# A change to a kernel

A Trainium2 kernel in Tile for eight cores. Each change is traced through the code before it is run; then its result is given, and at the end why.

## The reference

~~~python
import math
import jax, jax.numpy as jnp
from jax import lax
import numpy as np
D_MODEL = 2048
BATCH = 1
SEQ = 256
DEPTH = 1
MEM_LEN = 256
D_ATTN = D_MODEL // 2
D_POOL = D_MODEL - D_ATTN
DIFF_HEAD_DIM = 128
N_DIFF_HEADS = D_ATTN // (2 * DIFF_HEAD_DIM)
D_IN = 3 * D_ATTN + D_POOL
POOL_WINDOWS = (2, 4, 8, 16)
N_POOL_GROUPS = len(POOL_WINDOWS)
POOL_GROUP_DIM = D_POOL // N_POOL_GROUPS
N_XATTN_HEADS = 4
XATTN_HEAD_DIM = D_MODEL // N_XATTN_HEADS
D_FF = -(-8 * D_MODEL // (3 * 256)) * 256
Q_BLOCK = 128
EPS = 1e-6
NEG_INF = -1e30
kernel_name = "hymba_diffattn_pool_hybrid"
def _lambda_init(layer_idx):
    return 0.8 - 0.6 * math.exp(-0.3 * layer_idx)
def _rmsnorm(x, g):
    x32 = x.astype(jnp.float32)
    y = x32 * lax.rsqrt(jnp.mean(x32 * x32, axis=-1, keepdims=True) + EPS)
    return (y * g.astype(jnp.float32)).astype(x.dtype)
def _diff_attention(q, k, v, lam):
    B, S, H, _, d = q.shape
    nb = S // Q_BLOCK
    qh = q.transpose(0, 2, 3, 1, 4)
    kh = k.transpose(0, 2, 3, 1, 4)
    vh = v.transpose(0, 2, 1, 3)
    qb = qh.reshape(B, H, 2, nb, Q_BLOCK, d).transpose(3, 0, 1, 2, 4, 5)
    kpos = jnp.arange(S)
    scale = d ** -0.5
    def block(args):
        i, qi = args
        qpos = i * Q_BLOCK + jnp.arange(Q_BLOCK)
        s = jnp.einsum('bhmqd,bhmkd->bhmqk', qi, kh).astype(jnp.float32) * scale
        s = jnp.where(kpos[None, :] <= qpos[:, None], s, NEG_INF)
        p = jax.nn.softmax(s, axis=-1)
        wgt = p[:, :, 0] - lam * p[:, :, 1]
        return jnp.einsum('bhqk,bhkd->bhqd', wgt.astype(vh.dtype), vh)
    o = lax.map(block, (jnp.arange(nb), qb))
    return o.transpose(1, 0, 3, 2, 4).reshape(B, S, H, 2 * d)
def _multiscale_pool(u, w, scale):
    B, S, C = u.shape
    u32 = u.astype(jnp.float32)
    cs = jnp.concatenate([jnp.zeros((B, 1, C), jnp.float32), jnp.cumsum(u32, axis=1)], axis=1)
    csg = cs.reshape(B, S + 1, N_POOL_GROUPS, POOL_GROUP_DIM)
    ug = u32.reshape(B, S, N_POOL_GROUPS, POOL_GROUP_DIM)
    t = jnp.arange(S)
    outs = []
    for g, wl in enumerate(POOL_WINDOWS):
        upper = csg[:, 1:, g]
        lower = jnp.concatenate([jnp.zeros((B, wl - 1, POOL_GROUP_DIM), jnp.float32),
                                 csg[:, :S - wl + 1, g]], axis=1)
        cnt = jnp.minimum(t + 1, wl).astype(jnp.float32)[None, :, None]
        outs.append((upper - lower) / cnt - ug[:, :, g])
    pooled = jnp.stack(outs, axis=2).astype(u.dtype)
    mixed = jnp.einsum('bsgc,gcd->bsgd', pooled, w)
    return mixed.reshape(B, S, C) * scale
def _cross_attention(h, m, wq, wkv, wo):
    B, S, _ = h.shape
    M = m.shape[1]
    q = (h @ wq).reshape(B, S, N_XATTN_HEADS, XATTN_HEAD_DIM)
    kv = (m @ wkv).reshape(B, M, 2, N_XATTN_HEADS, XATTN_HEAD_DIM)
    k, v = kv[:, :, 0], kv[:, :, 1]
    s = jnp.einsum('bshd,bmhd->bhsm', q, k).astype(jnp.float32) * (XATTN_HEAD_DIM ** -0.5)
    p = jax.nn.softmax(s, axis=-1).astype(v.dtype)
    o = jnp.einsum('bhsm,bmhd->bshd', p, v).reshape(B, S, D_MODEL)
    return o @ wo
def _swiglu(h, w_gate, w_up, w_down):
    return (jax.nn.silu(h @ w_gate) * (h @ w_up)) @ w_down
def setup_float32(seed: int = 0) -> dict:
    key = jax.random.key(0)
    ks = jax.random.split(key, 24)
    def nrm(k, shape, s):
        return jax.random.normal(k, shape, jnp.float32) * s
    def gain(k, shape):
        return 1.0 + 0.02 * jax.random.normal(k, shape, jnp.float32)
    return {
        "x": nrm(ks[0], (BATCH, SEQ, D_MODEL), 1.0),
        "mem": nrm(ks[1], (BATCH, MEM_LEN, D_MODEL), 1.0),
        "norm_mix": gain(ks[2], (DEPTH, D_MODEL)),
        "w_in": nrm(ks[3], (DEPTH, D_MODEL, D_IN), D_MODEL ** -0.5),
        "lambda_q1": nrm(ks[4], (DEPTH, DIFF_HEAD_DIM), 0.1),
        "lambda_k1": nrm(ks[5], (DEPTH, DIFF_HEAD_DIM), 0.1),
        "lambda_q2": nrm(ks[6], (DEPTH, DIFF_HEAD_DIM), 0.1),
        "lambda_k2": nrm(ks[7], (DEPTH, DIFF_HEAD_DIM), 0.1),
        "subln": gain(ks[8], (DEPTH, 2 * DIFF_HEAD_DIM)),
        "pool_w": nrm(ks[9], (DEPTH, N_POOL_GROUPS, POOL_GROUP_DIM, POOL_GROUP_DIM), POOL_GROUP_DIM ** -0.5),
        "pool_scale": gain(ks[10], (DEPTH, D_POOL)),
        "w_o": nrm(ks[11], (DEPTH, D_MODEL, D_MODEL), D_MODEL ** -0.5),
        "norm_xattn": gain(ks[12], (DEPTH, D_MODEL)),
        "norm_mem": gain(ks[13], (DEPTH, D_MODEL)),
        "wq_x": nrm(ks[14], (DEPTH, D_MODEL, D_MODEL), D_MODEL ** -0.5),
        "wkv_x": nrm(ks[15], (DEPTH, D_MODEL, 2 * D_MODEL), D_MODEL ** -0.5),
        "wo_x": nrm(ks[16], (DEPTH, D_MODEL, D_MODEL), D_MODEL ** -0.5),
        "norm_ffn": gain(ks[17], (DEPTH, D_MODEL)),
        "w_gate": nrm(ks[18], (DEPTH, D_MODEL, D_FF), D_MODEL ** -0.5),
        "w_up": nrm(ks[19], (DEPTH, D_MODEL, D_FF), D_MODEL ** -0.5),
        "w_down": nrm(ks[20], (DEPTH, D_FF, D_MODEL), D_FF ** -0.5),
        "norm_final": gain(ks[21], (D_MODEL,)),
    }
def reference_float32(x, mem, norm_mix, w_in, lambda_q1, lambda_k1, lambda_q2, lambda_k2,
              subln, pool_w, pool_scale, w_o, norm_xattn, norm_mem, wq_x, wkv_x,
              wo_x, norm_ffn, w_gate, w_up, w_down, norm_final):
    B, S, _ = x.shape
    for l in range(DEPTH):
        lam_init = _lambda_init(l)
        h = _rmsnorm(x, norm_mix[l])
        proj = h @ w_in[l]
        q = proj[..., :D_ATTN].reshape(B, S, N_DIFF_HEADS, 2, DIFF_HEAD_DIM)
        k = proj[..., D_ATTN:2 * D_ATTN].reshape(B, S, N_DIFF_HEADS, 2, DIFF_HEAD_DIM)
        v = proj[..., 2 * D_ATTN:3 * D_ATTN].reshape(B, S, N_DIFF_HEADS, 2 * DIFF_HEAD_DIM)
        u = proj[..., 3 * D_ATTN:]
        lam = (jnp.exp(jnp.sum(lambda_q1[l].astype(jnp.float32) * lambda_k1[l].astype(jnp.float32)))
               - jnp.exp(jnp.sum(lambda_q2[l].astype(jnp.float32) * lambda_k2[l].astype(jnp.float32)))
               + lam_init)
        o_attn = _diff_attention(q, k, v, lam)
        o_attn = (_rmsnorm(o_attn, subln[l]) * (1.0 - lam_init)).reshape(B, S, D_ATTN)
        o_pool = _multiscale_pool(u, pool_w[l], pool_scale[l])
        x = x + jnp.concatenate([o_attn, o_pool], axis=-1) @ w_o[l]
        hx = _rmsnorm(x, norm_xattn[l])
        m = _rmsnorm(mem, norm_mem[l])
        x = x + _cross_attention(hx, m, wq_x[l], wkv_x[l], wo_x[l])
        hf = _rmsnorm(x, norm_ffn[l])
        x = x + _swiglu(hf, w_gate[l], w_up[l], w_down[l])
    return _rmsnorm(x, norm_final)
_drawn_inputs = setup_float32
def setup_float32(seed=0):
    import zlib
    import numpy as np
    out = dict(_drawn_inputs(seed))
    spreads = {}
    factors = {'norm_mix': 2.795,
     'lambda_q1': 7.738,
     'subln': 6.254,
     'pool_scale': 5.693,
     'norm_xattn': 8.0,
     'norm_mem': 8.0,
     'norm_ffn': 4.758,
     'norm_final': 2.764}
    for name, (base, spread) in spreads.items():
        noise = np.random.default_rng([zlib.crc32(name.encode()), seed]).standard_normal(out[name].shape)
        drawn = base * np.exp(spread * noise) if base else spread * noise
        out[name] = __import__('jax').numpy.asarray(drawn.astype(out[name].dtype))
    for name, factor in factors.items():
        out[name] = (out[name] * factor).astype(out[name].dtype)
    return out
def setup_inputs():
    return {k: jnp.asarray(v).astype(jnp.bfloat16) for k, v in setup_float32(0).items()}
def reference(**inputs):
    out = reference_float32(**{k: v.astype(jnp.float32) for k, v in inputs.items()})
    return jax.tree.map(lambda v: v.astype(jnp.bfloat16), out)
~~~

## The kernel

This version passes the check below. Parts that the changes do not touch are left out, as marked.

~~~python
import math
import numpy as np
import ml_dtypes
from concourse import mybir
import concourse.bass as bass
from concourse.libnrt import get_dma_mask_from_physical, logical_to_physical_core_id
GROUP = [list(range(8))]
EPS = 1e-6
ALL = ("core_a", "core_b", "hbm")
AF = mybir.ActivationFunctionType
OP = mybir.AluOpType
AX = mybir.AxisListType
ET = mybir.EngineType
def input_shard_spec():
    return {
        "x": (None, None, ALL),
        "mem": (None, None, ALL),
        "norm_mix": (None, ALL),
        "norm_mem": (None, ALL),
        "norm_xattn": (None, ALL),
        "norm_ffn": (None, ALL),
        "norm_final": (ALL,),
# ... lines 23 to 29 left out
def _consts():
# ... lines 31 to 33 left out
    for r in range(8):
# ... lines 35 to 37 left out
        for i in range(2):
# ... lines 39 to 44 left out
            A = np.where((s <= t) & (s > t - wl), 1.0 / cnt, 0.0) - (s == t)
            outh[r, :, i * 128:(i + 1) * 128] = A
        out[r, :, 256] = 1.0 - j
        out[r, :, 257] = j
    return out.astype(ml_dtypes.bfloat16), outh.astype(np.float16)
def kernel(tc, ins, outs):
    nc = tc.nc
    bf = mybir.dt.bfloat16
# ... lines 53 to 55 left out
    KB = 1024
# ... lines 57 to 59 left out
    with tc.sbuf_pool(name="sb", bufs=1) as sb, tc.psum_pool(name="ps", bufs=4) as pp:
        cur = [108 * KB]
        def at(off, shape, dt, name):
            return sb.tile(shape, dt, name=name, tag=name, offset=off)
        def new(shape, dt, name):
            n = 4 if dt == f32 else 2
            for s in shape[1:]:
                n *= s
            n = (n + 31) // 32 * 32
            t = at(cur[0], shape, dt, name)
            cur[0] += n
            assert cur[0] <= 200 * KB, (name, cur[0])
            return t
        def bank(dt=f32, tag="bk"):
            return pp.tile([128, 512 if dt == f32 else 1024], dt, name="bank", tag=tag)
        def acc():
            return bank(f32, "acc")
        xs = at(0, [128, 2, 256], bf, "xs")
        ms = at(1 * KB, [128, 2, 256], bf, "ms")
        XTt = [at(8 * KB, [128, 8, 128], hf, "XT00"), at(10 * KB, [128, 8, 128], hf, "XT01"), at(12 * KB, [128, 8, 256], hf, "XT1")]
        XT = [[XTt[0][:], XTt[1][:]], [XTt[2][:, :, 0:128], XTt[2][:, :, 128:256]]]
        MT = [at((24 + 4 * z) * KB, [128, 8, 256], hf, f"MT{z}") for z in range(2)]
        wi = at(32 * KB, [128, 2, 2, 8, 256], bf, "wi")
        wk = at(48 * KB, [128, 2, 8, 256], bf, "wk")
        wv = at(56 * KB, [128, 2, 8, 256], bf, "wv")
        wo = at(76 * KB, [128, 16, 256], bf, "wo")
        wq = at(84 * KB, [128, 16, 256], bf, "wq")
        wox = at(92 * KB, [128, 16, 256], bf, "wox")
        Exs = new([128, 8, 4], bf, "Exs")
        Ems = new([128, 8, 4], bf, "Ems")
        E1p = new([128, 8, 256], hf, "E1p")
        E1a = new([128, 8, 256], hf, "E1a")
        E2a = new([128, 8, 256], hf, "E2a")
        E2b = new([128, 8, 256], hf, "E2b")
        E2s = new([128, 8, 4], bf, "E2s")
        E3 = [[new([128, 8, 128], bf, f"E3{c}{s}") for s in range(2)] for c in range(2)]
        E4a = new([128, 8, 256], bf, "E4a")
        E4b = new([128, 8, 256], bf, "E4b")
        E4s = new([128, 8, 4], bf, "E4s")
        E5 = [new([128, 8, 256], bf, f"E5{i}") for i in range(5)] + [new([128, 8, 256], bf, "E55")]
        E6 = [new([128, 8, w], bf, f"E6{c}") for c, w in enumerate((258, 130, 130))]
        ORA = new([128, 2, 512], hf, "ORA")
        ORB = new([128, 2, 512], hf, "ORB")
        Kr = new([128, 2, 256], hf, "Kr")
        PTr = new([128, 2, 128], hf, "PTr")
        qR = new([128, 2, 128], hf, "qR")
        cst = new([128, 258], bf, "cst")
        idt = new([128, 128], bf, "idt")
        csth = new([128, 256], hf, "csth")
        idh = new([128, 128], hf, "idh")
        mask = cst[:, 0:256]
        ident = idt[:]
        Apool = csth[:, 0:128], csth[:, 128:256]
        identh = idh[:]
        grow = new([12, 128], bf, "grow")
        gmx = new([128, 4], bf, "gmx")
        gT = new([128, 48], f32, "gT")
        gF = new([128, 256], bf, "gF")
        pw = new([128, 2, 256], bf, "pw")
        ones = new([128, 128], f32, "ones")
        onesb = new([128, 128], bf, "onesb")
        o2048 = new([128, 1], bf, "o2048")
        small = new([128, 96], f32, "small")
        sqa = new([128, 256], bf, "sqa")
        sqd = new([128, 256], bf, "sqd")
        diag = new([128, 2, 128], f32, "diag")
# ... lines 126 to 129 left out
        sc = [0]
        def col(n=1):
            c = small[:, sc[0]:sc[0] + n]
            sc[0] += n
            return c
        SYNC = mybir.DependencyInfo(mybir.DependencyClass.Sync, mybir.DependencyReason.DATA)
        V, A, G, PE = nc.vector, nc.scalar, nc.gpsimd, nc.tensor
        recv = [*XTt, *MT, Exs, Ems, E1p, E1a, E2a, E2b, E2s, *E3[0], *E3[1], E4a, E4b, E4s, *E5, *E6, Kr, qR, PTr]
        x, mem = ins["x"], ins["mem"]
        wz = new([128, 256], bf, "wz")
        V.memset(onesb[:], 1.0)
        V.memset(wz[:], 0.0)
        G.affine_select(idt[:], onesb[:], [[1, 128]], OP.is_equal, 0.0, base=0, channel_multiplier=-1)
        nc.sync.dma_start(out=xs[:], in_=x[0].rearrange("(t p) f -> p t f", p=128))
        nc.scalar.dma_start(out=gmx[:, 0:2], in_=ins["norm_mix"][0].rearrange("(c p) -> p c", p=128))
        nc.scalar.dma_start(out=ms[:], in_=mem[0].rearrange("(t p) f -> p t f", p=128))
# ... lines 146 to 149 left out
        with tc.collective(replica_groups=GROUP, shared_outs=[t[:] for t in recv] + [ORA[:, 1, :], ORB[:, 1, :]], sems=37) as cc, \
                tc.manual_schedule():
            S = list(cc.sems)
            si = [0]
            L = S[36]
            sent = [0]
            def chip(arm):
                me = arm.logical % 8
                ph = [logical_to_physical_core_id(arm.logical - me + r, arm.node_id_4) for r in range(8)]
                return me, ph, [get_dma_mask_from_physical(ph[me], p) for p in ph]
            def mcast(dst, src):
                s = S[si[0]]
# ... lines 162 to 171 left out
                sent[0] += 16
                return lambda: cc.wait_inc(s, 64, acquire=[dst])
            def bcast(dst, src, pat="R p f -> S p R f"):
                s = S[si[0]]
                si[0] += 1
                inc = cc.remote_dma_broadcast_einops(dst, src, remote_sem=s, repeat=pat)
                return lambda: cc.wait_inc(s, inc, acquire=[dst])
            def pairx(parts):
                ws = []
                for _ in parts:
                    ws.append(S[si[0]])
                    si[0] += 1
                for arm in tc.SwitchCoreId([ET.Pool], n=128):
                    ph = logical_to_physical_core_id(arm.logical ^ 1, arm.node_id_4)
                    for s, (dst, src) in zip(ws, parts):
                        cc.remote_dma(dst, src, remote_sem=s, pid=ph % 8, routing_id=arm.pa.rid, dma_engine_mask=0xffff, local_sem=L)
                sent[0] += 16 * len(parts)
                return [lambda s=s, dst=dst: cc.wait_inc(s, 16, acquire=[dst]) for s, (dst, src) in zip(ws, parts)]
            def ld(out_, in_, after=None, eng=nc.sync):
                i = eng.dma_start(out=out_, in_=in_)
                if after is not None:
                    tc.add_manual_dep(getattr(i, "ins", i), getattr(after, "ins", after).name, SYNC, reason="pace")
                return i
            own = bass.ds(pid * 256, 256)
            A.preload_act_table_set("natural_log_exp_and_others")
            wiv = ins["w_in"][0].rearrange("(r z p) (s c) -> p r z s c", z=2, p=128, s=2)
            def ld_wi(z, s, q, after=None):
                ld(wi[:, z, s, 4 * q:4 * q + 4, :], wiv[:, 4 * q:4 * q + 4, z, s, bass.ds(j * 1024 + h * 256, 256)], after=after)
            wov = ins["w_o"][0].rearrange("(k p) c -> p k c", p=128)
            def ld_wo(q, n, after=None):
                ld(wo[:, 4 * q:4 * q + 4 * n, :], wov[:, 4 * q:4 * q + 4 * n, :], after=after)
            wqv = ins["wq_x"][0].rearrange("(r z p) c -> p r z c", p=128, z=2)
            wqt = wq[:].rearrange("p (r z) c -> p r z c", z=2)
            def ld_wq(z, r0, r1, after=None):
                ld(wqt[:, r0:r1, z, :], wqv[:, r0:r1, z, :], after=after)
            ld_wi(0, 0, 0)
            ld_wi(0, 0, 1)
            wkvv = ins["wkv_x"][0].rearrange("(r z p) (s c) -> p r z s c", z=2, p=128, s=2)
            def ld_kv(s, z, q, after=None):
                ld((wk, wv)[s][:, z, 4 * q:4 * q + 4, :], wkvv[:, 4 * q:4 * q + 4, z, s, own], after=after)
            def warm(n):
                b = bank()
                for _ in range(n):
                    PE.matmul(b[:, 0:256], wz[:, 0:128], wz[:], start=True, stop=True)
            warm(4)
            V.memset(ones[:], 1.0)
            V.tensor_copy(idh[:], idt[:])
            V.memset(o2048[:], 1.0 / 2048.0)
            epsc, epsd, l08 = col(1), col(1), col(1)
            V.memset(epsc, EPS)
            V.memset(epsd, EPS / 256.0)
            V.memset(l08, math.log(0.8))
            f0 = col(2)
            mhalf = col(1)
            V.memset(mhalf, -0.5)
            def rsqrt(o_, i_, by16=False, bias=0.0):
                A.activation(o_, i_, AF.Ln, bias=epsd if by16 else epsc, scale=1.0 / 256.0 if by16 else 1.0)
                return A.activation(o_, o_, AF.Exp, scale=-0.5, bias=bias)
            def part_sq(src):
                p = col(2)
                A.activation(sqa[:], src[:, 0, :], AF.Square, scale=2048.0 ** -0.5, accum_out=p[:, 0:1])
                V.scalar_tensor_tensor(sqd[:], src[:, 1, :], 1.0 / 2048.0, src[:, 1, :], OP.mult, OP.mult, accum_out=p[:, 1:2])
                return p
            def send_sq(p, Es, hl):
                V.tensor_copy(hl[:, 0:2], p)
                V.tensor_tensor(hl[:, 2:4], p, hl[:, 0:2], OP.subtract)
                return bcast(Es[:], hl[:])
            def rstd(E, by16):
                ss, rs = col(2), col(2)
                V.reduce_sum(ss, E[:].rearrange("p r (l t) -> p t l r", l=2), AX.XY)
                rsqrt(rs, ss, by16)
                return rs
            def rowb(rs, c=1.0, out_=None):
                for t in range(2):
                    V.tensor_scalar(diag[:, t, :], ident, rs[:, t:t + 1], None, OP.mult)
                b = bank()
                for t in range(2):
                    PE.matmul(b[:, t * 128:(t + 1) * 128], ones[:], diag[:, t, :], start=True, stop=True)
                A.activation((out_ or rsB)[:], b[:, 0:256], AF.Copy, scale=c)
            def xpose(src, z):
                b = bank(bf)
                for t in range(2):
                    PE.transpose(b[:, t * 128:(t + 1) * 128], src[:, t, z * 128:(z + 1) * 128], ident)
                return b
            xsT = new([128, 2, 2, 128], hf, "xsT")
            hlx = new([128, 4], bf, "hlx")
# ... lines 258 to 261 left out
            for z in range(2):
                b = xpose(xs, z)
                V.tensor_scalar(xsT[:, z, 0, :], b[:, 0:128], gT[:, z:z + 1], None, OP.mult)
                gi = A.activation(xsT[:, z, 1, :], b[:, 128:256], AF.Copy, scale=gT[:, z:z + 1])
                if z == 0:
                    for t in range(2):
# ... lines 268 to 270 left out
            wx.append(send_sq(part_sq(xs), Exs, hlx))
            ld_wi(1, 0, 0, after=gi)
            ld_wi(1, 0, 1)
            ld(cst[:], cdram[bass.ds(pid, 1), :, :].rearrange("a p f -> p (a f)"))
            for z in range(2):
                for q in range(2):
                    ld_wi(z, 1, q)
            ld(gmx[:, 2:4], ins["norm_mem"][0].rearrange("(c p) -> p c", p=128), eng=G)
            for i, n in enumerate(("lambda_q1", "lambda_q2", "lambda_k1", "lambda_k2")):
                ld(grow[8 + i:9 + i, :], ins[n][0:1, :], eng=G)
            for n, r in (("subln", 4), ("norm_xattn", 0), ("norm_ffn", 2)):
                ld(grow[r:r + 2, :], ins[n][0].rearrange("(a b) -> a b", b=128), eng=G)
            ld(grow[6:8, :], ins["pool_scale"][0, bass.ds(h * 256, 256)].rearrange("(a b) -> a b", b=128), eng=G)
            warm(6)
            bqk = [acc(), acc()]
            bvu = [acc(), acc()]
            def sp2(ap):
                return ap.rearrange("p (t f) -> p t f", f=128)
            def mm_qk(z, r0, r1, ts, ms_=(0, 1)):
                for t in ts:
                    for m in ms_:
                        for r in range(r0, r1):
                            PE.matmul(bqk[m][:, t * 128:(t + 1) * 128], wi[:, z, 0, r, m * 128:(m + 1) * 128], XT[z][t][:, r, :],
                                      start=z == 0 and r == 0 and t == 0, stop=z == 1 and r == 7 and t == 1)
            def mm_vu(z, r0, r1):
                for t in range(2):
                    for r in range(r0, r1):
                        PE.matmul(bvu[t][:, 0:256], XT[z][t][:, r, :], wi[:, z, 1, r, :], start=z == 0 and r == 0, stop=z == 1 and r == 7)
            for w in wx:
# ... lines 300 to 306 left out
            for m in range(2):
                mm_qk(1, 4, 8, (0, 1), (m,))
                gi = V.tensor_tensor(ORA[:, 0, m * 256:(m + 1) * 256], bqk[m][:, 0:256], rsB[:], OP.mult)
                if m == 0:
                    gi0 = gi
            (w_a,) = pairx([(ORA[:, 1, :], ORA[:, 0, :])])
            ld(csth[:], hdram[bass.ds(pid, 1), :, :].rearrange("a p f -> p (a f)"), after=gi0)
            ld(pw[:], ins["pool_w"][0, bass.ds(h, 1), :, :].rearrange("a (t p) f -> p (a t) f", p=128))
            for q in range(2):
                ld_kv(0, 0, q)
            ld_wo(2, 2)
            V.tensor_scalar(gT[:, 16:18], gmx[:, 2:4], 1.0 / 16.0, None, OP.mult)
            bmt = [xpose(ms, z) for z in range(2)]
            A.activation(msT[:, 0, :], bmt[0][:, 0:256], AF.Copy, scale=gT[:, 16:17])
            w_m0 = mcast(MT[0][:], msT[:, 0, :])
            V.tensor_scalar(msT[:, 1, :], bmt[1][:, 0:256], gT[:, 17:18], None, OP.mult)
# ... lines 323 to 327 left out
            P = at(100 * KB, [128, 2, 256], hf, "P")
            mx, sm, rc = col(2), col(2), col(2)
            oraf = ORA[:].rearrange("p a f -> p (a f)")
            orbf = ORB[:].rearrange("p a f -> p (a f)")
# ... lines 332 to 340 left out
            for m in range(2):
                V.reduce_max(mx[:, m:m + 1], bs[m][:, 0:256], AX.X, negate=True)
                A.activation(P[:, m, :], bs[m][:, 0:256], AF.Exp, bias=mx[:, m:m + 1], scale=1.0, accum_out=sm[:, m:m + 1])
            gp = bank(bf)
            PE.transpose(gp[:, 0:12], grow[:], ident[0:12, 0:12])
            V.tensor_copy(gT[:, 34:44], gp[:, 2:12])
            V.tensor_scalar(gT[:, 32:34], gp[:, 0:2], 1.0 / 16.0, None, OP.mult)
            ls, le, nlam = col(2), col(2), col(1)
            lsb = new([128, 4], bf, "lsb")
            V.tensor_tensor(ls, gT[:, 40:42], gT[:, 42:44], OP.mult)
            V.tensor_copy(lsb[:, 0:2], ls)
            V.tensor_tensor(lsb[:, 2:4], ls, lsb[:, 0:2], OP.subtract)
            rsm = rstd(Ems, True)
            mm_vu(1, 0, 4)
# ... lines 355 to 373 left out
            kvb = [acc() for _ in range(4)]
            def proj_k(z, r0, r1):
                for t in range(2):
                    for r in range(r0, r1):
                        PE.matmul(kvb[t][:, 0:256], wk[:, z, r, t * 128:(t + 1) * 128], MT[z][:, r, :], start=z == 0 and r == 0, stop=z == 1 and r == 7)
            def proj_v(z, r0, r1):
                for r in range(r0, r1):
                    for t in range(2):
                        PE.matmul(kvb[2 + t][:, 0:256], MT[z][:, r, t * 128:(t + 1) * 128], wv[:, z, r, :], start=z == 0 and r == 0, stop=z == 1 and r == 7)
# ... lines 383 to 433 left out
            def ssqs(sq_, hl, Es):
                bq2 = bank()
                for t in range(2):
                    for c in range(2):
                        PE.matmul(bq2[:, t:t + 1], sq_[:, c, t * 128:(t + 1) * 128], o2048[:], start=c == 0, stop=c == 1)
                V.tensor_copy(hl[:, 0:2], bq2[:, 0:2])
                gi = V.tensor_tensor(hl[:, 2:4], bq2[:, 0:2], hl[:, 0:2], OP.subtract)
                return bcast(Es[:], hl[:]), gi
# ... lines 442 to 445 left out
            def p2(ct, att, hs):
                E, k0 = (E1av, 0) if att else (E1pv, 8)
                for hh in hs:
                    for d in range(2):
                        PE.matmul(bb[ct][:, 0:256], wo[:, k0 + 2 * hh + d, ct * 128:(ct + 1) * 128], E[:, 4 * hh + d:4 * hh + d + 3:2, :],
                                  start=False, stop=att == 1 and hh == 3 and d == 1)
# ... lines 452 to 467 left out
            proj_k(1, 0, 4)
            w, gi = ssqs(sq2, hl2, E2s)
            ws.append(w)
            for ct in range(2):
                A.copy(x1[:, ct, :], bb[ct][:, 0:256])
                V.tensor_scalar(x1g[:, ct, :], x1[:, ct, :], gT[:, 34 + ct:35 + ct], None, OP.mult)
            for w in ws:
                w()
            ld_wq(1, 4, 8, after=gM_)
            ld_kv(0, 1, 1, after=gi)
            for q in range(2):
                ld_kv(1, 0, q, after=gi)
            woxv = ins["wo_x"][0].rearrange("(r z p) c -> p r z c", p=128, z=2)
            woxt = wox[:].rearrange("p (r z) c -> p r z c", z=2)
            def ld_wox(q, after=None):
                ld(woxt[:, :, q, :], woxv[:, :, q, :], after=after)
            qL = at(16 * KB, [128, 2, 128], hf, "qL")
            qS = new([128, 2, 128], hf, "qS")
            qb = [bank() for _ in range(2)]
            for c, E in enumerate((E2a, E2b)):
                for r in range(8):
                    for d in range(2):
                        PE.matmul(qb[d][:, 0:256], wq[:, 2 * r + c, d * 128:(d + 1) * 128], E[:, r, 0:256],
                                  start=c == 0 and r == 0, stop=c == 1 and r == 7)
            for d in range(2):
                gi = V.tensor_copy(qS[:, d, :], qb[d][:, bass.ds(jo * 128, 128)])
                A.copy(qL[:, d, :], qb[d][:, bass.ds(j * 128, 128)])
            (w_q,) = pairx([(qR[:], qS[:])])
# ... lines 496 to 499 left out
            for t in range(2):
                gi = V.tensor_tensor(Ko[:, t, :], kvb[t][:, 0:256], rsBm[:], OP.mult)
            ld_wox(0, after=gi)
            ld_wox(1)
            (w_k,) = pairx([(Kr[:], Ko[:])])
            rs2 = rstd(E2s, True)
            scl, scl2 = col(1), col(1)
            V.tensor_scalar(scl, rs2[:, 0:1], f0[:, 0:1], 512.0 ** -0.5, OP.mult, OP.mult)
            V.tensor_scalar(scl2, rs2[:, 1:2], f0[:, 1:2], 512.0 ** -0.5, OP.mult, OP.mult)
            V.tensor_tensor(scl, scl, scl2, OP.add)
            proj_v(0, 0, 6)
            w_k()
# ... lines 512 to 514 left out
            uv = ins["w_up"][0].rearrange("(r z p) c -> p r z c", p=128, z=2)
            def ld_gu(i, k, up, r0, r1, after=None):
                c0, c1 = ((0, 256), (256, 704))[i]
                ld(gu[i][:, up, :, :].rearrange("p (r z) c -> p r z c", z=2)[:, r0:r1, k, :], (uv if up else gv)[:, r0:r1, k, c0:c1], after=after)
            bS = bank()
            for d in range(4):
                kk = Ko[:, d, :] if d < 2 else Kr[:, d - 2, :]
                qq = qL[:, d, :] if d < 2 else qR[:, d - 2, :]
                PE.matmul(bS[:, 0:256], qq, kk, start=d == 0, stop=d == 3)
            mx2, sm2 = col(1), col(1)
            V.reduce_max(mx2, bS[:, 0:256], AX.X)
            V.tensor_scalar(mx2, mx2, scl, -1.0, OP.mult, OP.mult)
            px = at(18 * KB, [128, 256], hf, "px")
            pn = at(18 * KB + 512, [128, 256], hf, "pn")
            A.activation(px[:], bS[:, 0:256], AF.Exp, bias=mx2, scale=scl, accum_out=sm2)
            V.reciprocal(sm2, sm2)
            V.tensor_scalar(pn[:], px[:], sm2, None, OP.mult)
# ... lines 532 to 536 left out
            pT = new([128, 2, 128], hf, "pT")
            gi = V.tensor_copy(pT[:], sp2(bt3[:, 0:256]))
            (w_p,) = pairx([(PTr[:], pT[:])])
            ld_gu(0, 0, 0, 0, 4, after=gi)
            proj_v(1, 5, 8)
            Vo = new([128, 2, 256], hf, "Vo")
            A.activation(Vo[:, 0, :], kvb[2][:, 0:256], AF.Copy, scale=rsm[:, 0:1])
            V.tensor_scalar(Vo[:, 1, :], kvb[3][:, 0:256], rsm[:, 1:2], None, OP.mult)
            M3 = at(20 * KB, [128, 2, 2, 128], bf, "M3")
            b3 = [[bank(), bank()] for _ in range(2)]
            ws = []
            for s, pt in ((0, pT), (1, PTr)):
                if s == 1:
                    w_p()
                for c in range(2):
# ... lines 552 to 555 left out
                    else:
                        gi = A.copy(M3[:, c, s, :], b3[s][c][:, 0:128])
                    ws.append(bcast(E3[c][s][:], M3[:, c, s, :]))
            for w in ws:
                w()
            ld_gu(0, 0, 0, 4, 8, after=gi)
            ld_gu(0, 1, 0, 0, 4)
            x2 = at(84 * KB, [128, 2, 256], f32, "x2")
# ... lines 564 to 567 left out
            b4 = [bank(), bank()]
            for n, (c, s, ct) in enumerate(((0, 0, 0), (0, 0, 1), (1, 0, 0), (0, 1, 0), (1, 1, 0), (1, 0, 1), (0, 1, 1), (1, 1, 1))):
                for r in range(8):
                    cs = (s + r) % 2 * 128
# ... lines 572 to 574 left out
            for ct in range(2):
                gi = V.scalar_tensor_tensor(M4[:, ct, :], b4[ct][:, 0:256], gT[:, 34 + ct:35 + ct], x1g[:, ct, :], OP.mult, OP.add)
                ws.append(bcast((E4a, E4b)[ct][:], M4[:, ct, :]))
            for ct in range(2):
                V.tensor_tensor(x2[:, ct, :], b4[ct][:, 0:256], x1[:, ct, :], OP.add)
                A.activation(sq2[:, ct, :], x2[:, ct, :], AF.Square)
            for w in ws:
                w()
            ld_gu(0, 1, 0, 4, 8, after=gi)
            for q in range(2):
                ld_gu(0, 0, 1, 4 * q, 4 * q + 4)
            E4 = (E4a, E4b)
            gs = at(24 * KB, [128, 3, 256], f32, "gs")
            us = at(27 * KB, [128, 2, 256], f32, "us")
            sg = at(29 * KB, [128, 3, 256], f32, "sg")
            hid = at(88 * KB, [128, 6, 256], bf, "hid")
            def gated(i, bg, n=128):
                V.tensor_tensor(gs[0:n, i % 3, :], bg, rsB[0:n, :], OP.mult)
                A.activation(sg[0:n, i % 3, :], gs[0:n, i % 3, :], AF.Silu)
            def hidden(i, bu, n=128):
                V.tensor_tensor(us[0:n, i % 2, :], bu, rsB[128 - n:128, :], OP.mult)
                gi = V.tensor_tensor(hid[0:n, i, :], us[0:n, i % 2, :], sg[0:n, i % 3, :], OP.mult)
                (mcast if i < 2 else bcast)(E5[i][0:n, :, :], hid[0:n, i, :])()
                return gi
            def prj(b, ws_, c):
                for r in range(8):
                    PE.matmul(b[:, 0:256], ws_(2 * r + c), E4[c][:, r, 0:256], start=c == 0 and r == 0, stop=c == 1 and r == 7)
            def wsel(q, up, c0):
                return lambda k: (gu[0] if q == 0 else gu[1])[:, up, k, c0:c0 + 128]
            if True:
                if True:
                    bg, bu = [acc(), acc()], [acc(), acc()]
                    q = 0
                    prj(bg[0], wsel(q, 0, 0), 0)
                    w, gs_ = ssqs(sq2, hl4, E4s)
                    for ct in range(2):
                        A.copy(x2b[:, ct, :], x2[:, ct, :])
                    w()
                    ld_gu(0, 1, 1, 0, 8, after=gs_)
                    for up in range(2):
                        for k in range(2):
                            for rh in range(2):
                                ld_gu(1, k, up, 4 * rh, 4 * rh + 4)
                    wd = at(0, [128, 5, 8, 256], bf, "wd")
                    wdl = at(20 * KB, [128, 4, 256], bf, "wdl")
                    wdv = ins["w_down"][0].rearrange("(R f) c -> R f c", f=704)
                    for i in range(4):
                        ld(wd[:, i, :, :], wdv[:, i * 128:(i + 1) * 128, :].rearrange("R p c -> p R c"))
                    prj(bg[1], wsel(q, 0, 128), 0)
                    parts = [(0, 0, 256), (1, 0, 128), (1, 128, 256)]
                    by = [bank() for _ in parts]
                    for n, (t, c0, c1) in enumerate(parts):
                        for ct in range(c0 // 128, c1 // 128):
                            PE.matmul(by[n][:, ct * 128 - c0:(ct + 1) * 128 - c0], x2b[:, ct, t * 128:(t + 1) * 128], ident, start=ct * 128 == c0, stop=False)
                    for z in range(2):
                        prj(bg[z], wsel(q, 0, z * 128), 1)
            rs4 = rstd(E4s, False)
            for z in range(2):
                prj(bu[z], wsel(0, 1, z * 128), 0)
            rowb(rs4)
            A.preload_act_table_set("silu_and_others")
            for z in range(2):
                gated(z, bg[z][:, 0:256])
            for t in E6:
                V.memset(t[:], 0.0)
            for z in range(2):
                prj(bu[z], wsel(0, 1, z * 128), 1)
                hidden(z, bu[z][:, 0:256])
            gc = at(100 * KB, [128, 16, 128], bf, "gc")
            def gcpy(up, k):
                V.tensor_copy(gc[:, k::2, up * 64:(up + 1) * 64], gu[1][:, up, k::2, 384:448])
            bg = [acc(), acc(), acc()]
            for c in range(2):
                for z in range(3):
                    prj(bg[z], wsel(1, 0, z * 128), c)
                    if c == 1:
                        gated(2 + z, bg[z][:, 0:256])
            gcpy(0, 0)
            gcpy(0, 1)
            gcpy(1, 0)
            bu = []
            for c in range(2):
                for z in range(3):
                    if c == 0:
                        bu.append(acc())
                    prj(bu[z], wsel(1, 1, z * 128), c)
                    if c == 1:
                        if z == 0:
                            gcpy(1, 1)
                        gi = hidden(2 + z, bu[z][:, 0:256])
                        if z == 0:
                            ld(wd[:, 4, :, :], wdv[:, 512:640, :].rearrange("R p c -> p R c"), after=gi)
                            for two in range(2):
                                ld(wdl[64 * two:64 * two + 64, :, :], wdv[two::2, 640:704, :].rearrange("R p c -> p R c"))
                            ld(gF[:], ins["norm_final"][:].unsqueeze(0).to_broadcast([128, 256]))
            bl2 = acc()
            for c in range(2):
                prj(bl2, lambda k: gc[:, k, :], c)
            gated(5, bl2[0:64, 0:256], 64)
            hidden(5, bl2[64:128, 0:256], 64)
            A.preload_act_table_set("natural_log_exp_and_others")
            def down(n, i):
                t, c0, c1 = parts[n]
                for r in range(8 if i < 5 else 4):
                    w = wd[:, i, r, c0:c1] if i < 5 else wdl[:, r, c0:c1]
                    PE.matmul(by[n][:, 0:c1 - c0], E5[i][:, r if i < 5 else 2 * r, t * 128:(t + 1) * 128], w, start=False, stop=i == 5 and r == 3)
            for n, i in ((0, 0), (1, 0), (2, 0), (0, 1), (1, 1), (2, 1), (0, 2), (1, 2), (0, 3), (1, 3)):
                down(n, i)
            M6 = [at(82 * KB + 544 * n, [128, c1 - c0 + 2], bf, f"M6{n}") for n, (t, c0, c1) in enumerate(parts)]
            yo = at(92 * KB, [128, 2, 8, 256], bf, "yo")
            p6 = col(4)
            V.memset(M6[2][:, 129:130], 0.0)
            V.tensor_copy(E5[5][64:128, 0::2, :], E5[5][0:64, 1::2, :])
            def send_y(n):
                t, c0, c1 = parts[n]
                w = c1 - c0
                tot = p6[:, n:n + 1]
                A.activation(sqa[:, 0:w], by[n][:, 0:w], AF.Square, scale=2048.0 ** -0.5, accum_out=tot)
                V.tensor_tensor(M6[n][:, 0:w], by[n][:, 0:w], gF[:, c0:c1], OP.mult)
                V.tensor_copy(M6[n][:, w:w + 1], tot)
                if n < 2:
                    V.tensor_tensor(M6[n][:, w + 1:w + 2], tot, M6[n][:, w:w + 1], OP.subtract)
                s = S[si[0]]
                si[0] += 1
                for arm in tc.SwitchCoreId([ET.Pool], n=128):
                    me, ph, ms_ = chip(arm)
                    es = [e for e in range(16) if ms_[0] >> e & 1][:8]
                    cc.remote_dma_fused([bass.RemoteDMATransfer(
                        dma_engine_mask=sum(1 << e for e in es), src=bass.Src(M6[n][:]),
                        dsts=[bass.Dst(E6[n][:, me], rid=arm.pa.rid, pnc=ph[0] % 8, write_sem=s.sem)])], local_sem=L)
                    if me == 0:
                        cc.wait_inc(s, 64, acquire=[E6[n][:]])
                sent[0] += 8
                return lambda: None
            ssy = col(3)
            down(0, 4)
            down(0, 5)
            w_y = send_y(0)
            down(1, 4)
            down(1, 5)
            w_y1 = send_y(1)
            for i in range(2, 6):
                down(2, i)
            w_y2 = send_y(2)
            w_y()
            V.reduce_sum(ssy[:, 0:1], E6[0][:, :, 256:258], AX.XY)
            V.tensor_scalar(ssy[:, 0:1], ssy[:, 0:1], EPS, None, OP.add)
            G.tensor_tensor(ssy[:, 0:1], ssy[:, 0:1], mhalf, OP.pow)
            w_y1()
            V.reduce_sum(ssy[:, 1:2], E6[1][:, :, 128:130], AX.XY)
            V.tensor_scalar(ssy[:, 1:2], ssy[:, 1:2], EPS, None, OP.add)
            V.tensor_scalar(yo[:, 0, 0:4, :], E6[0][:, 0:4, 0:256], ssy[:, 0:1], None, OP.mult)
            w_y2()
            V.reduce_sum(ssy[:, 2:3], E6[2][:, :, 128:129], AX.XY)
            V.tensor_tensor(ssy[:, 2:3], ssy[:, 2:3], ssy[:, 1:2], OP.add)
            G.tensor_tensor(ssy[:, 2:3], ssy[:, 2:3], mhalf, OP.pow)
            V.tensor_scalar(yo[:, 0, 4:8, :], E6[0][:, 4:8, 0:256], ssy[:, 0:1], None, OP.mult)
            cc.wait_inc(L, sent[0], acquire_for_writing=[ORA[:, 0, :]], block_collective=True)
            for p, r0, r1 in ((0, 0, 3), (1, 0, 3), (0, 3, 5), (1, 3, 8)):
                V.tensor_scalar(yo[:, 1, r0:r1, 128 * p:128 * p + 128], E6[1 + p][:, r0:r1, 0:128], ssy[:, 2:3], None, OP.mult)
            A.activation(yo[:, 1, 5:8, 0:128], E6[1][:, 5:8, 0:128], AF.Copy, scale=ssy[:, 2:3])
        for t, r0, r1, eng in ((0, 0, 4, nc.sync), (0, 4, 8, nc.sync), (1, 0, 3, nc.sync), (1, 3, 8, nc.scalar)):
            eng.dma_start(out=out[0, t * 128:(t + 1) * 128, r0 * 256:r1 * 256], in_=yo[:, t, r0:r1, :].rearrange("p r f -> p (r f)"))
~~~

## The check

Each version is built for the chip and then run in the instruction-level simulator with its race detector on. The run must end, and the outputs must be finite and agree with the reference within bounds. A version can fail by a data race, a semaphore race, a deadlock, NaN or inf, wrong values, a read of memory that it has not written, or a refusal by the build. The simulator fills memory that was never written with NaN and refuses most reads of bytes that still belong to an earlier tile. Tile gives a tile its slot at its first write; tiles of one tag take their slots in the order in which the code first writes them, while other ready work may be reordered; a deadlock over slots is found when the kernel is built.

## Change 1, to the kernel above

~~~diff
--- before.py
+++ after.py
@@ -222,8 +222,6 @@
             V.memset(epsd, EPS / 256.0)
             V.memset(l08, math.log(0.8))
             f0 = col(2)
-            mhalf = col(1)
-            V.memset(mhalf, -0.5)
             def rsqrt(o_, i_, by16=False, bias=0.0):
                 A.activation(o_, i_, AF.Ln, bias=epsd if by16 else epsc, scale=1.0 / 256.0 if by16 else 1.0)
                 return A.activation(o_, o_, AF.Exp, scale=-0.5, bias=bias)
@@ -590,7 +588,7 @@
             hid = at(88 * KB, [128, 6, 256], bf, "hid")
             def gated(i, bg, n=128):
                 V.tensor_tensor(gs[0:n, i % 3, :], bg, rsB[0:n, :], OP.mult)
-                A.activation(sg[0:n, i % 3, :], gs[0:n, i % 3, :], AF.Silu)
+                return A.activation(sg[0:n, i % 3, :], gs[0:n, i % 3, :], AF.Silu)
             def hidden(i, bu, n=128):
                 V.tensor_tensor(us[0:n, i % 2, :], bu, rsB[128 - n:128, :], OP.mult)
                 gi = V.tensor_tensor(hid[0:n, i, :], us[0:n, i % 2, :], sg[0:n, i % 3, :], OP.mult)
@@ -618,8 +616,6 @@
                     wd = at(0, [128, 5, 8, 256], bf, "wd")
                     wdl = at(20 * KB, [128, 4, 256], bf, "wdl")
                     wdv = ins["w_down"][0].rearrange("(R f) c -> R f c", f=704)
-                    for i in range(4):
-                        ld(wd[:, i, :, :], wdv[:, i * 128:(i + 1) * 128, :].rearrange("R p c -> p R c"))
                     prj(bg[1], wsel(q, 0, 128), 0)
                     parts = [(0, 0, 256), (1, 0, 128), (1, 128, 256)]
                     by = [bank() for _ in parts]
@@ -648,7 +644,10 @@
                 for z in range(3):
                     prj(bg[z], wsel(1, 0, z * 128), c)
                     if c == 1:
-                        gated(2 + z, bg[z][:, 0:256])
+                        gi = gated(2 + z, bg[z][:, 0:256])
+                        if z == 0:
+                            for i in range(3):
+                                ld(wd[:, i, :, :], wdv[:, i * 128:(i + 1) * 128, :].rearrange("R p c -> p R c"), after=gi)
             gcpy(0, 0)
             gcpy(0, 1)
             gcpy(1, 0)
@@ -663,7 +662,8 @@
                             gcpy(1, 1)
                         gi = hidden(2 + z, bu[z][:, 0:256])
                         if z == 0:
-                            ld(wd[:, 4, :, :], wdv[:, 512:640, :].rearrange("R p c -> p R c"), after=gi)
+                            for i in (3, 4):
+                                ld(wd[:, i, :, :], wdv[:, i * 128:(i + 1) * 128, :].rearrange("R p c -> p R c"), after=gi)
                             for two in range(2):
                                 ld(wdl[64 * two:64 * two + 64, :, :], wdv[two::2, 640:704, :].rearrange("R p c -> p R c"))
                             ld(gF[:], ins["norm_final"][:].unsqueeze(0).to_broadcast([128, 256]))
@@ -678,22 +678,16 @@
                 for r in range(8 if i < 5 else 4):
                     w = wd[:, i, r, c0:c1] if i < 5 else wdl[:, r, c0:c1]
                     PE.matmul(by[n][:, 0:c1 - c0], E5[i][:, r if i < 5 else 2 * r, t * 128:(t + 1) * 128], w, start=False, stop=i == 5 and r == 3)
-            for n, i in ((0, 0), (1, 0), (2, 0), (0, 1), (1, 1), (2, 1), (0, 2), (1, 2), (0, 3), (1, 3)):
+            for n, i in ((0, 0), (0, 1), (1, 0), (0, 2), (1, 1), (0, 3), (1, 2), (0, 4), (1, 3)):
                 down(n, i)
             M6 = [at(82 * KB + 544 * n, [128, c1 - c0 + 2], bf, f"M6{n}") for n, (t, c0, c1) in enumerate(parts)]
             yo = at(92 * KB, [128, 2, 8, 256], bf, "yo")
-            p6 = col(4)
-            V.memset(M6[2][:, 129:130], 0.0)
             V.tensor_copy(E5[5][64:128, 0::2, :], E5[5][0:64, 1::2, :])
             def send_y(n):
                 t, c0, c1 = parts[n]
                 w = c1 - c0
-                tot = p6[:, n:n + 1]
-                A.activation(sqa[:, 0:w], by[n][:, 0:w], AF.Square, scale=2048.0 ** -0.5, accum_out=tot)
+                A.activation(sqa[:, 0:w], by[n][:, 0:w], AF.Square, scale=2048.0 ** -0.5, accum_out=M6[n][:, w:w + 2].bitcast(f32))
                 V.tensor_tensor(M6[n][:, 0:w], by[n][:, 0:w], gF[:, c0:c1], OP.mult)
-                V.tensor_copy(M6[n][:, w:w + 1], tot)
-                if n < 2:
-                    V.tensor_tensor(M6[n][:, w + 1:w + 2], tot, M6[n][:, w:w + 1], OP.subtract)
                 s = S[si[0]]
                 si[0] += 1
                 for arm in tc.SwitchCoreId([ET.Pool], n=128):
@@ -707,31 +701,28 @@
                 sent[0] += 8
                 return lambda: None
             ssy = col(3)
-            down(0, 4)
             down(0, 5)
             w_y = send_y(0)
             down(1, 4)
             down(1, 5)
             w_y1 = send_y(1)
-            for i in range(2, 6):
+            for i in range(6):
                 down(2, i)
             w_y2 = send_y(2)
-            w_y()
-            V.reduce_sum(ssy[:, 0:1], E6[0][:, :, 256:258], AX.XY)
-            V.tensor_scalar(ssy[:, 0:1], ssy[:, 0:1], EPS, None, OP.add)
-            G.tensor_tensor(ssy[:, 0:1], ssy[:, 0:1], mhalf, OP.pow)
-            w_y1()
-            V.reduce_sum(ssy[:, 1:2], E6[1][:, :, 128:130], AX.XY)
+            def tots(n, w):
+                V.reduce_sum(ssy[:, n:n + 1], E6[n][:, :, w:w + 2].bitcast(f32), AX.XY)
+            tots(0, 256)
+            rsqrt(ssy[:, 0:1], ssy[:, 0:1])
+            tots(1, 128)
             V.tensor_scalar(ssy[:, 1:2], ssy[:, 1:2], EPS, None, OP.add)
-            V.tensor_scalar(yo[:, 0, 0:4, :], E6[0][:, 0:4, 0:256], ssy[:, 0:1], None, OP.mult)
-            w_y2()
-            V.reduce_sum(ssy[:, 2:3], E6[2][:, :, 128:129], AX.XY)
-            V.tensor_tensor(ssy[:, 2:3], ssy[:, 2:3], ssy[:, 1:2], OP.add)
-            G.tensor_tensor(ssy[:, 2:3], ssy[:, 2:3], mhalf, OP.pow)
-            V.tensor_scalar(yo[:, 0, 4:8, :], E6[0][:, 4:8, 0:256], ssy[:, 0:1], None, OP.mult)
+            for q in range(2):
+                V.tensor_scalar(yo[:, 0, 4 * q:4 * q + 4, :], E6[0][:, 4 * q:4 * q + 4, 0:256], ssy[:, 0:1], None, OP.mult)
+            tots(2, 128)
+            A.activation(ssy[:, 2:3], ssy[:, 2:3], AF.Ln, bias=ssy[:, 1:2])
+            A.activation(ssy[:, 2:3], ssy[:, 2:3], AF.Exp, scale=-0.5)
             cc.wait_inc(L, sent[0], acquire_for_writing=[ORA[:, 0, :]], block_collective=True)
-            for p, r0, r1 in ((0, 0, 3), (1, 0, 3), (0, 3, 5), (1, 3, 8)):
+            for p, r0, r1 in ((0, 0, 3), (1, 0, 3), (0, 3, 5), (1, 3, 5), (1, 5, 8)):
                 V.tensor_scalar(yo[:, 1, r0:r1, 128 * p:128 * p + 128], E6[1 + p][:, r0:r1, 0:128], ssy[:, 2:3], None, OP.mult)
             A.activation(yo[:, 1, 5:8, 0:128], E6[1][:, 5:8, 0:128], AF.Copy, scale=ssy[:, 2:3])
-        for t, r0, r1, eng in ((0, 0, 4, nc.sync), (0, 4, 8, nc.sync), (1, 0, 3, nc.sync), (1, 3, 8, nc.scalar)):
+        for t, r0, r1, eng in ((0, 0, 4, nc.sync), (0, 4, 8, nc.sync), (1, 0, 3, nc.sync), (1, 3, 5, nc.sync), (1, 5, 8, nc.scalar)):
             eng.dma_start(out=out[0, t * 128:(t + 1) * 128, r0 * 256:r1 * 256], in_=yo[:, t, r0:r1, :].rearrange("p r f -> p (r f)"))
~~~

### Trace

1. Hunks in order.
   - `mhalf` and its memset go.
   - `gated` returns its Silu instruction.
   - The loads of `wd[:, 0..3]` leave the place after `wdv`. Slices 0 to 2 are loaded after `gated(2)`, and slices 3 and 4 after `hidden(2)`.
   - The `down` order changes: `(2, *)` moves to the end and `(0, 4)` moves earlier.
   - `p6`, the memset of `M6[2][:, 129:130]` and the hi/lo copies go. `accum_out` now writes `M6[n][:, w:w + 2].bitcast(f32)`.
   - The tail reads `E6[n][:, :, w:w + 2].bitcast(f32)` and replaces the GpSimd `pow` with Ln and Exp on ScalarE.
   - The last output rows are split into 3 to 5 and 5 to 8.

2. Does a removed name still have a reader? `mhalf` was read only by the two `G.tensor_tensor(... OP.pow)` lines, and both are removed. `p6` was read only through `tot`, which is also removed. The calls `w_y()`, `w_y1()` and `w_y2()` invoked `lambda: None`. The real wait is `cc.wait_inc(s, 64, acquire=[E6[n][:]])` inside `send_y`, which stays. No wait is lost.

3. `wd` pacing. `gated` returns the result of `A.activation`, a kind of handle that `ld(wi..., after=gi)` already passes. At c=1, z=0, `gi` is the Silu of index 2, and three loads are issued with an edge from it. That Silu needs `prj(bg[0], wsel(1, 0, 0), ...)`, whose `gu[1]` loads were issued earlier on the sync queue. It needs nothing from `wd`, so no cycle forms. In the up loop at c=1, z=0, slices 3 and 4 follow `hidden(2)`, whose chain also reads only `gu[1]`, E4 and `rsB`. All five slices are loaded in code order before the first `down(0, 0)`, so the data dependence exists.

4. Could the later first write of `wd` let another tile claim its bytes? `wd` occupies 5*8*256*2 = 20480 bytes at offset 0, ending where `wdl` begins. The printed tiles on those bytes (`xs`, `ms`, the XT tiles, `qL`, `px`, `pn`) are finished with by the attention score and softmax work. `gs` begins at 24 KB. The printed code therefore writes nothing there between the old and new load points. Later loading also cannot expose an earlier reader.

5. Does the new loop variable `i` damage anything? In the gate loop the outer names are `c` and `z`. In the up loop, `gi` is consumed inside the new load loop before it is reassigned. The later `q` loop is in the tail, after `wsel(q, ...)` has been evaluated. No captured value changes.

6. Down coverage, by hand. For n=0 the list gives 0, 1, 2, 3, 4, then `down(0, 5)`. For n=1 it gives 0, 1, 2, 3, then 4 and 5 explicitly. For n=2, `range(6)` gives 0 to 5. Every pair occurs once, and `stop` falls at i=5, r=3.
   The copy into `E5[5][64:128, 0::2, :]` still precedes all i=5 products. Each `by[n]` is its own bank, and its first `x2b` matmul sets start. For n=0 the ct=1 matmul has start=False on columns whose bits the first cleared, so it overwrites them. Under the Trainium skill's PSUM page, later accumulation without first_mm then adds. Matmuls into `by[1]` while `by[0]` is evacuated use different banks.

7. Bitcast alignment on the sending side. M6 starts at 82 KB + 544n, a multiple of 4. For n=0, w=256 gives byte 512; for n=1 and 2, w=128 gives byte 256. Each pair is one aligned fp32 word, as the SBUF page's operand-start rule requires. The tile is 258 or 130 columns wide, so the word ends exactly at its edge. The 516-byte M6[0] fits its 544-byte pitch.
   The accumulator writes both halves of all 128 partitions, and the tensor_tensor writes columns 0 to w. The send of `M6[n][:]` therefore reads no unwritten byte, and the removed memset of column 129 is covered.

8. Receiving side. E6 rows are 516 or 260 bytes, both multiples of 4, so the bitcast has eight fp32 elements at steps of 129 or 65. On core 0 all eight ranks write before the wait for 64 is met (8 senders, 8 engines each). On other cores E6 is zero from the memsets, and fp32 zero is the same bit pattern. The reduction yields one fp32 per partition.

9. Could the low half of an fp32, seen as bf16, look like NaN? Its exponent field is all ones for about 1 pattern in 256, so some such halves are likely among 128*3*8 values. No compute instruction reads these columns as bf16: the tensor_scalar reads stop at 256 or 128. Only the remote DMA moves them, bf16 to bf16. The Trainium skill assigns casts to transfers whose dtypes differ, so this is a plain copy. A simulator finite check inside that copy would object, but no printed line shows one. This stays open as a risk.

10. Arithmetic of the tail. `rsqrt(ssy0)` is exp(-0.5*ln(1.0*ss + `epsc`)) with EPS added once, in place of the removed add. For rows of t=1, `ssy1` = total1 + EPS, and Ln takes bias `ssy[:, 1:2]`, a [128, 1] fp32 operand, giving ln(total2 + total1 + EPS). On idle cores the argument is EPS, so it is finite. Square is scaled by 2048^-0.5, so the totals are the mean square. The set with both ln and exp is preloaded after the last Silu. In-place updates pass through the same tile columns, so VectorE to ScalarE dependences are tracked.

11. `yo` coverage for t=1. Rows 0 to 3 are written for both halves, rows 3 to 5 by `(0, 3, 5)` and `(1, 3, 5)`, and rows 5 to 8 by `A.activation` for columns 0 to 127 and `(1, 5, 8)` for 128 to 255. Outputs 0 to 3, 3 to 5 and 5 to 8 name each row once. The DMAs come after their writers.

12. Weighing. Order, coverage, alignment, EPS and table set all close. The riskiest access is the fp32 total carried in two bf16 columns. It closes on `w:w + 2` being aligned, written whole by `accum_out` and read only through the fp32 view in `tots`. The remaining doubt is a finiteness check on the bf16 transfer, which would be met first and would give NaN. A pass is forecast, with that doubt kept in the number.

Verdict before the run: it passes the check (chance of passing: 62 in 100).

### Result

The version produced NaN or inf.

~~~text
concourse.bass_interp.WorkerFailure: Worker process crashed during simulation: 2 (exit code 1), 4 (exit code 1), 7 (exit code 1)
Worker 2 raised bass_rust.NonfiniteError: M62_2324 has 1 nan elements, 0.006009615384615385%
(The other workers' errors are in this exception's `raised`, and on stderr.)
~~~

## Trying a fix

Step 9 names this fault. `M62_2324` is `M6[2]`; one NaN at 0.006009615% means 16640 = 128*130 elements, the whole bf16 `M6[n][:]` that `bass.Src` reads. Both ends of this transfer, for all three parts, must be viewed as fp32; the total stays whole.

~~~diff
--- before.py
+++ after.py
@@ -695,6 +695,6 @@
                     es = [e for e in range(16) if ms_[0] >> e & 1][:8]
                     cc.remote_dma_fused([bass.RemoteDMATransfer(
-                        dma_engine_mask=sum(1 << e for e in es), src=bass.Src(M6[n][:]),
-                        dsts=[bass.Dst(E6[n][:, me], rid=arm.pa.rid, pnc=ph[0] % 8, write_sem=s.sem)])], local_sem=L)
+                        dma_engine_mask=sum(1 << e for e in es), src=bass.Src(M6[n][:].bitcast(f32)),
+                        dsts=[bass.Dst(E6[n][:, me].bitcast(f32), rid=arm.pa.rid, pnc=ph[0] % 8, write_sem=s.sem)])], local_sem=L)
                     if me == 0:
                         cc.wait_inc(s, 64, acquire=[E6[n][:]])
~~~

Rows of 258 and 130 bf16 columns become 129 and 65 aligned fp32 words. A word made of two finite bf16 products is finite, because its exponent lies in the upper half, and the total is a finite fp32. Bytes, engines and counts stay the same. The risks are a check that goes by the tile's own dtype, or a remote destination refused as a bitcast view of a shared buffer. Neither looks likely enough to outweigh a pass. Chance of passing: 77 in 100.

The patched version passed the check.

The pass confirms that the refusal follows the dtype of the transfer's views, not the tiles' declared bf16. Both views changed in one run, so "Both ends of this transfer" and "must" are unproven: neither end was tried alone. Typing the tiles f32, with bf16 views for the products, might be another cure. The patch moves the same bytes in the same order and only quiets the check; it gives up nothing of the change. The patched version was not run on a chip.

## Why change 1 failed

The simulator judges a transferred tile under the dtype of the view that moves it. The low half of an fp32 spells a bf16 NaN when its bits 14 to 7 are all ones and its bits 6 to 0 are not all zero, about 1 value in 258 if the bits are evenly spread. Formerly each total went as real bf16 numbers, a high and a low part, or one part and a zero. On a chip the transfer casts nothing, by the Trainium skill's DMA page.

The trace in hindsight. Step 9 reached the mechanism and then weighed it wrongly. It wrote "some such halves are likely among 128*3*8 values" and then "no printed line shows one", treating the finiteness check as doubtful. The check lists NaN or inf as a failure beside its demand for finite outputs, and the dtype was printed: `M6` came from `at(..., bf, ...)`. By the step's own rate, 3072 values over 256 give about 12 bad halves in the run, so a check on the bf16 transfer was nearly certain to fire. Step 12 then kept a pass. It also wrote that the total is "read only through the fp32 view in `tots`", which is false: the send reads all of `M6[n][:]` as bf16, as steps 7 and 9 had said.

Step 7 established alignment and full writing, but did not ask what the bytes spell as bf16, the type under which they are sent. The patched version keeps that layout and changes only the type of the two views.

Step 2 called `cc.wait_inc(s, 64, acquire=[E6[n][:]])` the real wait. It only declares a count; the later readers of `E6[n]` wait. The conclusion that no ordering was lost stands.

To carry over. When a change packs an fp32 word into two columns of a bf16 tile that is sent under a bf16 view, compute how often its low half reads as a bf16 NaN or infinity. Count that as a failure under a simulator that tests the transfer as bf16, even if no compute instruction uses the half.
